# A change to a kernel

A Trainium2 kernel in raw Bass. Each change is traced through the code before it is run; then its result is given, and at the end why.

## The inputs

From the reference program:

~~~python
D_MODEL = 1024
BATCH = 1
SEQ = 2048
DEPTH = 2
DEC_BATCH = 8
DEC_SEQ = 1
PAST_LEN = 8192
PAGE_SIZE = 128
MIX_WIDTH = D_MODEL
A_HEADS = 8
A_HEAD_DIM = MIX_WIDTH // 2 // A_HEADS
A_WIDTH = A_HEADS * A_HEAD_DIM
Q_BLOCK = 128
B_GROUPS = 8
B_WIDTH = MIX_WIDTH - A_WIDTH
B_GROUP_DIM = B_WIDTH // B_GROUPS
B_CHUNK = 128
C_HEADS = 4
C_WIDTH = MIX_WIDTH
C_HEAD_DIM = C_WIDTH // C_HEADS
C_CHUNK = 128
CONV_W = 4
N_ATTN_LAYERS = (DEPTH + 1) // 2
N_MLSTM_LAYERS = DEPTH // 2
EVEN_COLS = 4 * A_WIDTH + A_HEADS + 3 * B_WIDTH
ODD_COLS = 3 * C_WIDTH + 2 * C_HEADS
EPS = 1e-6
kernel_name = "fox_gmlp_mlstm_hybrid_step"
F32 = jnp.float32
~~~

The reference program's inputs, by name, type and shape:

~~~text
x_prompt: float32 [1, 2048, 1024]
x_sample: float32 [8, 1, 1024]
cache_k: float32 [1, 640, 128, 8, 64]
cache_v: float32 [1, 640, 128, 8, 64]
cache_logf: float32 [1, 640, 128, 8]
state_c: float32 [1, 8, 4, 256, 256]
state_n: float32 [1, 8, 4, 256]
state_m: float32 [1, 8, 4]
state_conv: float32 [1, 8, 3, 1024]
page_table: int32 [8, 64]
norm_g: float32 [2, 1024]
final_g: float32 [1024]
even_w_in: float32 [1, 1024, 3592]
even_b_f: float32 [1, 8]
gmlp_ln_g: float32 [1, 512]
gmlp_ln_b: float32 [1, 512]
gmlp_w_s: float32 [1, 8, 128, 128]
gmlp_b_s: float32 [1, 8, 128]
even_w_out: float32 [1, 1024, 1024]
odd_w_in: float32 [1, 1024, 3080]
odd_b_i: float32 [1, 4]
odd_b_f: float32 [1, 4]
conv_w: float32 [1, 4, 1024]
conv_b: float32 [1, 1024]
mlstm_w_q: float32 [1, 4, 256, 256]
mlstm_w_k: float32 [1, 4, 256, 256]
mlstm_w_v: float32 [1, 4, 256, 256]
mlstm_norm_g: float32 [1, 1024]
mlstm_skip: float32 [1, 1024]
odd_w_out: float32 [1, 1024, 1024]
~~~

## The kernel

This version passes the check below. Parts that the changes do not touch are left out, as marked.

~~~python
import concourse.bass as bass
from concourse import mybir
from contextlib import ExitStack
F32 = mybir.dt.float32
BF16 = mybir.dt.bfloat16
I32 = mybir.dt.int32
ALU = mybir.AluOpType
ACT = mybir.ActivationFunctionType
AX = mybir.AxisListType
P = 128
D = 1024
KC = D // P
SEQ = 2048
NT = SEQ // P
NB = 8
PAGES = 64
N_PHYS = 640
AH, AD = 8, 64
AW = AH * AD
BW = 512
BG = 8
CH, CD = 4, 256
CW = CH * CD
# ... lines 24 to 30 left out
def wait_stage(eng, stage, tile, back=0, per_tile=1, nth=None):
    nth = per_tile if nth is None else nth
    eng.wait_ge(stage, (tile + (LEAD - back)) * per_tile + nth)
def wait_dma(eng, stage, tile, back=0, dmas=1):
# ... lines 35 to 37 left out
        self.sem, self.names = sem, names
# ... lines 39 to 42 left out
class Scope:
# ... lines 44 to 51 left out
    def sb(self, name, shape, dt=F32, side="left"):
        return self.stack.enter_context(self.nc.sbuf_tensor(f"{self.tag}_{name}", shape, dt, side=side))
    def ps(self, name, shape=(P, 512), dt=F32):
        return self.stack.enter_context(self.nc.psum_tensor(f"{self.tag}_{name}", list(shape), dt))
    def sem(self, name):
        self.taken.append(self.nc.alloc_semaphore(name=f"{self.tag}_{name}"))
        return self.taken[-1]
    def sems(self, names):
        return {n: self.sem(n) for n in names.split()}
def even_project(nc, io, keep):
    with ExitStack() as stack:
# ... lines 63 to 86 left out
        pages = s.sb("pages", [1, NB * PAGES], I32)
# ... lines 88 to 91 left out
        BANK = {"vb": PJ[0], "u": PJ[1], "zb": PJ[2], "za": PJ[3], "q": PJ[0], "k": PJ[1], "v": PJ[2]}
        SBANK = {"vb": PJ[0], "u": PJ[1], "zb": PJ[2], "za": PJ[3], "q": TR[0], "k": TR[1], "v": MX}
        w_s_in = xT[1]
        SROW = {"vb": 0, "u": 32, "zb": 64, "za": 96, "q": 0, "k": 32, "v": 64}
# ... lines 96 to 101 left out
            const = s2.sem("const")
# ... lines 103 to 229 left out
                    op = nc.tensor.transpose(TR[g // 4][:, (g % 4) * P:(g % 4 + 1) * P], w_s_in[:, g, :], keep["ident"][:])
# ... lines 231 to 233 left out
                    op = nc.tensor.transpose(TR[0][:, k * NB:(k + 1) * NB], xs[:, k * P:(k + 1) * P], keep["ident"][0:NB, 0:NB])
# ... lines 235 to 437 left out
                        op = nc.tensor.transpose(TR[k // 4][:, (k % 4) * P:(k % 4 + 1) * P], x_in[slot][:, k * P:(k + 1) * P], keep["ident"][:])
# ... lines 439 to 467 left out
def decode_softmax(nc, io, keep):
    HG = AH * PAGES
    with ExitStack() as st:
        s = Scope(nc, st, "dm")
        rows = s.sb("rows", [P, 4, D])
# ... lines 473 to 491 left out
        turned, copied = s.sem("turned"), s.sem("copied")
        scanned, shifted = s.sem("scanned"), s.sem("shifted")
        summed, biased, peaked = s.sem("summed"), s.sem("biased"), s.sem("peaked")
        peak = Chain(s.sem("peak"), "top turn_top top1 diag spread".split())
        lowered, best_step, exped = s.sem("lowered"), s.sem("best_step"), s.sem("exped")
        scores = keep["scores"]
        pair = lambda ap, i: ap[:, 2 * i:2 * i + 2]
        flat = lambda i: pair(scores, i).rearrange("p b h g -> p (b h) g")
        heads = lambda ap: ap.rearrange("p (n g) -> p n g", g=PAGES)
# ... lines 501 to 540 left out
            nc.scalar.activation(keep["negc"][:].rearrange("p t h -> p h t"), B[7][:, 0:P].rearrange("p (h t) -> p h t", t=NT), ACT.Copy, scale=-1.0).then_inc(gate.sem, 1)
# ... lines 542 to 557 left out
                                    keep["ident"][0:NB, 0:NB].unsqueeze(2).to_broadcast([NB, NB, AH]), ALU.mult).then_inc(gate.sem, 1)
# ... lines 559 to 594 left out
            nc.vector.tensor_scalar(diag[:], keep["ident"][0:NB * AH, 0:NB * AH], top1[:], None, ALU.mult).then_inc(peak.sem, 1)
# ... lines 596 to 605 left out
        def _(pe):
# ... lines 607 to 609 left out
                    op = nc.tensor.transpose(B[2 * i + h // 4][:, (h % 4) * P:(h % 4 + 1) * P], rows[:, i, h:D:AH], keep["ident"][:])
# ... lines 611 to 616 left out
                    nc.tensor.matmul(B[b][:], keep["after"][:], lf[:, b, :], start=True, stop=False)
                    nc.tensor.matmul(B[b][:], keep["ones"][:], rows[:, i, HG * j:HG * j + HG], start=False, stop=True).then_inc(summed, 1)
            turn(0)
            gate.wait(pe, "cum")
            nc.tensor.matmul(B[6][:, 0:NB * AH], keep["ones"][0:NB, :], each[:].rearrange("p b h -> p (b h)"), start=True, stop=True)
            nc.tensor.matmul(B[7][:, 0:P], keep["upto"][:], plf_h[:].rearrange("p h t -> p (h t)"), start=True, stop=False)
            nc.tensor.matmul(B[7][:, 0:P], keep["ones"][:], pincl[:], start=False, stop=True).then_inc(gate.sem, 1)
# ... lines 624 to 632 left out
            nc.tensor.transpose(B[1][0:NB * AH, 0:P], top[:], keep["ident"][:]).then_inc(peak.sem, 1)
            peak.wait(pe, "spread")
            nc.tensor.matmul(B[2][:, 0:NB * AH], keep["ones"][0:NB * AH, :], diag[:], start=True, stop=True).then_inc(peak.sem, 1)
def attend(nc, io, keep):
    with ExitStack() as st:
        s = Scope(nc, st, "at")
        w_out, w_in = keep["w_out"], keep["w_out_in"]
# ... lines 640 to 657 stand in the diff
        pc = s.sb("pc", [P, 4, P], BF16)
        sel = s.sb("sel", [P, HP, P], BF16)
# ... lines 660 to 675 stand in the diff
        x_put = [s.sem(f"x_put{i}") for i in range(2)]
        q_scored, maxed = s.sem("q_scored"), s.sem("maxed")
        lowered, limited = s.sem("lowered"), s.sem("limited")
# ... lines 679 to 687 stand in the diff
        first = [0]
        for u in range(UN):
# ... lines 690 to 696 stand in the diff
            qi, b = divmod(n - first[u], u // HP + 1)
            return u, qi, b, 512 if b < u // HP else (qi + 1) * P
        def slot2(i):
            u = unit_of[i]
            j = i - first[u]
            lo = P * max(0, j - 4 * (u // HP))
            return u, j, lo, 512 - lo
        p1_end = []
        for u in range(UN):
            window = count(u) - 1
            for n in range(count(u)):
                ahead = count(u + 1) if u + 1 < UN else 0
# ... lines 709 to 715 stand in the diff
        for k in range(TAIL):
# ... lines 717 to 768 stand in the diff
                elif hp < 3 and g + 1 < GR:
                    events = [("k", 4 * g + 2 + 2 * hp + t, 0) for t in range(2)] + events
# ... lines 771 to 777 stand in the diff
            t_end.append(len(turns))
# ... lines 779 to 789 stand in the diff
        k_turn = {a: e for e, (kind, a, _) in enumerate(turns) if kind == "k"}
        loads = [e for e, (kind, _, _) in enumerate(turns) if kind in "kqx"]
        load_no = {e: n for n, e in enumerate(loads)}
        def t_bank(e):
            return (T, Y, O, Z)[e % 4] if e < t_end[0] - 1 else T
# ... lines 795 to 797 left out
        main = st.enter_context(ExitStack())
        block = main.enter_context(nc.Block())
        early = sum(e < t_end[0] for e in loads)
# ... lines 801 to 816 stand in the diff
        @block.sync
        def _(sp):
            sp.dma_start(pages[:], io["page_table"]).then_inc(pages_in, 16)
# ... lines 820 to 834 stand in the diff
            with nc.allow_non_contiguous_dma(reason="gates are eight wide, convolution weights by channel"):
                sp.dma_start(QT[2][:, 400:464].rearrange("p (k c) -> p k c", k=KC), io["odd_w_in"][:, 3 * CW:3 * CW + 8].rearrange("(k p) c -> p k c", p=P)).then_inc(soon["gates"], 16)
                sp.dma_start(QT[2][:, 464:468], io["odd_b_i"].partition_broadcast(P)).then_inc(soon["small"], 16)
                sp.dma_start(QT[2][:, 468:472], io["odd_b_f"].partition_broadcast(P)).then_inc(soon["small"], 16)
                sp.dma_start(QT[2][:, 472:480], io["conv_b"].rearrange("(c p) -> p c", p=P)).then_inc(soon["small"], 16)
                for j in range(4):
                    sp.dma_start(QT[2][:, 480:512].rearrange("p (k j) -> p k j", k=KC)[:, :, j], io["conv_w"][j, :].rearrange("(c p) -> p c", p=P)).then_inc(soon["small"], 16)
            sp.dma_start(KT[:, 3, D:2 * D], io["norm_c"].partition_broadcast(P)).then_inc(soon["small"], 16)
        @block.gpsimd
# ... lines 844 to 849 stand in the diff
            pool.wait_ge(const, 3)
            n = 3
            for hh in range(2):
                rows = slice(64 * hh, 64 * hh + 64)
                for half in range(2):
                    nc.gpsimd.affine_select(out=m_qk[rows, half, :], in_=m_qk[rows, half, :], compare_op=ALU.is_ge, fill=NEG,
                                            base=-64 * half, pattern=[[1, P]], channel_multiplier=-1).then_inc(const, 1)
                    nc.gpsimd.affine_select(out=m_kq[rows, half, :], in_=m_kq[rows, half, :], compare_op=ALU.is_ge, fill=NEG,
                                            base=64 * half, pattern=[[-1, P]], channel_multiplier=1).then_inc(const, 1)
                    n += 2
                for hp in range(HP):
                    nc.gpsimd.affine_select(out=sel[rows, hp, :], in_=ones_bf[rows, :], compare_op=ALU.is_ge, fill=0.0,
                                            base=-3 * hp, pattern=[[0, P]], channel_multiplier=1).then_inc(const, 1)
                    n += 1
            pool.wait_ge(const, n)
            for hh in range(2):
                rows = slice(64 * hh, 64 * hh + 64)
                for hp in range(HP):
                    nc.gpsimd.affine_select(out=sel[rows, hp, :], in_=sel[rows, hp, :], compare_op=ALU.is_ge, fill=0.0,
                                            base=3 * hp + 2, pattern=[[0, P]], channel_multiplier=-1).then_inc(const, 1)
# ... lines 870 to 896 left out
        def _(act):
            def evacuate(e):
                kind, a, half = turns[e]
                T = t_bank(e)
                act.wait_ge(turned, e + 1)
                if kind == "d":
                    nc.scalar.activation(keep["s_dec"][:, 4 * a:4 * a + 4], T[:, 0:4], ACT.Copy).then_inc(evac, 1)
                elif kind == "m":
# ... lines 905 to 910 stand in the diff
                    at = slice((a % 4) * P, (a % 4 + 1) * P)
                    if kind == "x" and a // 4 >= 2 - half:
                        act.wait_ge(projected, 8 * (a // 4 - 1 + half))
                    if kind == "k":
                        dst = KT[:, :, a * P:(a + 1) * P]
                    else:
                        dst = yB[:, :, at] if half else yA[(a // 4) % 2][:, :, at]
                    nc.scalar.activation(dst, T[:].rearrange("p (k n) -> p k n", k=4), ACT.Copy).then_inc(evac, 1)
            def exp(i):
# ... lines 920 to 954 stand in the diff
                act.dma_start(V[:, 2 * k:2 * k + 2, :].rearrange("p t c -> p (t c)"), io["odd_w_in"][k * P:(k + 1) * P, 0:CW]).then_inc(soon["first"], 16)
# ... lines 956 to 963 stand in the diff
        def _(dve):
            by_pair = lambda ap: ap.rearrange("p t (b a) -> p t a b", a=2)
            c_piece = lambda n: cpc.rearrange("p t (a c) -> p t a c", a=2)[:, :, :, n:3 * HP:3]
            m_piece = lambda n: pc[:].rearrange("p t (a c) -> p t a c", a=2)[:, :, :, n]
# ... lines 968 to 980 stand in the diff
                dve.wait_ge(q_scored, 2 * (n + 1))
                if n == first[u] and u:
                    dve.wait_ge(lowered, u)
                nc.vector.tensor_reduce(mpart[:, qi, :, b], S1[:, :, 0:width], AX.X, ALU.max).then_inc(maxed, 1)
                if n + 1 == first[u + 1]:
                    limit(u)
            def limit(u):
                g = u // HP
# ... lines 989 to 1011 stand in the diff
                rows = yA[(u // HP) % 2][:, u % HP, :]
# ... lines 1013 to 1034 stand in the diff
                dve.wait_ge(projected, y + 1)
                dve.wait_ge(x_got[y % 2], 16 * (y // 2 + 1))
                nc.vector.tensor_tensor(xh[y % 2][:], xh[y % 2][:], y_bank(y), ALU.add).then_inc(h_ready, 1)
            for n in range(first[1]):
                maximum(n)
            for i in range(STEPS + TAIL):
                if i < STEPS:
# ... lines 1042 to 1054 stand in the diff
                    page_pair(k)
                for y in y_at[i]:
                    residual(y)
        @block.tensor
        def _(pe):
            halves = (slice(0, 64), slice(64, 128))
            def turn(e):
                kind, a, half = turns[e]
                T = t_bank(e)
                if t_end[0] - 1 > e >= 4:
                    pe.wait_ge(evac, e - 3)
                elif e >= 4:
                    pe.wait_ge(evac, e)
                if kind == "d":
# ... lines 1069 to 1079 stand in the diff
                        op = nc.tensor.matmul(T[:, t * P:(t + 1) * P], cpc[:, 4 * a + t, :], keep["ident_bf"][:], start=True, stop=True)
                else:
                    n = load_no[e]
# ... lines 1083 to 1091 stand in the diff
                g, hp = u // HP, u % HP
                if n == first[u]:
                    pe.wait_ge(evac, max(q_turn[u], k_turn[4 * g + 3], t_end[0] - 1 - GR) + 1)
# ... lines 1095 to 1113 left out
            def score_keys(i):
                u, j, lo, n = slot2(i)
# ... lines 1116 to 1128 left out
                for hh, rows in enumerate(halves):
                    nc.tensor.matmul(S2[:, hh, 0:n], ones_bf[rows, :], mT[u % 2][rows, lo:512],
                                     start=False, stop=True, skip_group_check=True).then_inc(k_scored, 1)
            def product(i):
                u, j, lo, n = slot2(i)
# ... lines 1134 to 1150 stand in the diff
                if y == 0:
                    pe.wait_ge(w_in, 16 * KC)
                if y % 8 == 0:
                    pe.wait_ge(gated, HP * (g + 1))
# ... lines 1155 to 1171 left out
            for i in range(STEPS):
# ... lines 1173 to 1176 left out
                here = list(range(t_end[i], t_end[i + 1]))
                for e in here:
                    if turns[e][0] != "m":
                        turn(e)
                for y in y_at[i]:
# ... lines 1182 to 1187 stand in the diff
                    if turns[e][0] == "m":
                        turn(e)
            product(STEPS - 1)
            for i in range(STEPS, STEPS + TAIL):
# ... lines 1192 to 1198 left out
        with ExitStack() as st2:
# ... lines 1200 to 1205 left out
            rows, xs, vs, own = yA[0][0:NB, 0:2, :].rearrange("p a n -> p (a n)"), yA[1][0:NB, 0:2, :].rearrange("p a n -> p (a n)"), stage[0][0:NB, :], stage[1][0:NB, :]
# ... lines 1207 to 1226 left out
                nc.vector.tensor_copy(attT, keep["s_dec"][:, 0:4 * NB].rearrange("p (b c) -> p c b", c=4)).then_inc(step.sem, 1)
                step.wait(dve, "pick")
                nc.vector.tensor_tensor(picked, Z[0:NB, 0:NB * AH].rearrange("p (b h) -> p b h", b=NB),
                                        keep["ident"][0:NB, 0:NB].unsqueeze(2).to_broadcast([NB, NB, AH]), ALU.mult).then_inc(step.sem, 1)
# ... lines 1231 to 1251 left out
                nc.tensor.matmul(Z[0:NB, 0:NB * AH], keep["ones"][:, 0:NB], keep["w_sum"][:], start=True, stop=True)
                for c in range(4):
                    op = nc.tensor.transpose(T[0:NB, c * P:(c + 1) * P], attT[:, c, :], keep["ident"][:])
# ... lines 1255 to 1257 left out
                    op = nc.tensor.transpose(Y[:, k * NB:(k + 1) * NB], rows[:, k * P:(k + 1) * P], keep["ident"][0:NB, 0:NB])
# ... lines 1259 to 1265 left out
def mlstm(nc, io, keep):
    with ExitStack() as st:
        s = Scope(nc, st, "ml")
        heads, w_xc, x, few = keep["KT_heads"], keep["V_first"][:].rearrange("p (k a) c -> p k (a c)", k=KC), keep["QT_x"], keep["QT_small"]
# ... lines 1270 to 1276 left out
        soon = keep["early"]
# ... lines 1278 to 1309 left out
            loads, const = s2.sem("loads"), s2.sem("const")
# ... lines 1311 to 1342 left out
                        sp.dma_start(w_zo[:, k, lo:lo + CW], io["odd_w_in"][k * P:(k + 1) * P, CW + lo:2 * CW + lo]).then_inc(sem, 16)
# ... lines 1344 to 1604 left out
                                op = nc.tensor.transpose(B[4 * j + h][:, (2 * e + c) * P:(2 * e + c + 1) * P], src[:, h, c, e * P:(e + 1) * P], keep["ident"][:])
# ... lines 1606 to 1620 left out
                        op = nc.tensor.transpose(B[4 + k // 4][:, (k % 4) * P:(k % 4 + 1) * P], x[:, k * P:(k + 1) * P], keep["ident"][:])
# ... lines 1622 to 1650 left out
                    nc.tensor.matmul(B[2][:, 12:16], keep["ones"][:], lf[:], start=True, stop=True)
                    nc.tensor.matmul(B[2][0:CH, 16:17], lf[:], keep["ones"][:, 0:1], start=True, stop=True).then_inc(q["p_cum"], 1)
# ... lines 1653 to 1658 left out
                    nc.tensor.transpose(B[2][0:CH, 32:32 + P], gg[:], keep["ident"][:]).then_inc(q["p_gT"], 1)
# ... lines 1660 to 1667 left out
                    nc.tensor.transpose(B[2][:, 20:24], M[:], keep["ident"][0:CH, 0:CH]).then_inc(q["p_M"], 1)
# ... lines 1669 to 1678 left out
                        op = nc.tensor.transpose(B[k // 4][:, (k % 4) * P:(k % 4 + 1) * P], cv[:, k, :], keep["ident"][:])
# ... lines 1680 to 1715 left out
        with ExitStack() as st2:
# ... lines 1717 to 1734 left out
            SLOTS = 3
            C = [w_zo[:, i, :].rearrange("p (h c v) -> p h c v", h=CH, c=2) for i in range(SLOTS)]
# ... lines 1737 to 1743 left out
            STRIP = (32, 64, 0, 0, 96, 32)
            BANK = (B[1], B[2], B[3], B[6], B[4], B[5])
# ... lines 1746 to 1756 left out
            turned, yT_ready, projected, summed = (s2.sem(i) for i in ("turned", "yT_ready", "projected", "summed"))
# ... lines 1758 to 1966 left out
                do_gate("prior", lambda: V.tensor_tensor(pr[:], lf[:], m4[:], ALU.add))
# ... lines 1968 to 2087 left out
                            op = nc.tensor.transpose(T[k // 4][:, (k % 4) * P:(k % 4 + 1) * P], y[t % 2][:, k * P:(k + 1) * P], keep["ident"][:])
# ... lines 2089 to 2151 left out
                        nc.tensor.matmul(B[3][:, 0:NB * CH], keep["ones"][0:NB, :], ad[:].rearrange("p b h -> p (b h)"), start=True, stop=True).then_inc(step.sem, 1)
# ... lines 2153 to 2158 left out
    io = {
        "x_prompt": ins["x_prompt"].rearrange("a s d -> (a s) d"),
        "x_sample": ins["x_sample"].rearrange("b a d -> (b a) d"),
        "cache_k": ins["cache_k"].rearrange("l n p h d -> (l n p) (h d)"),
        "cache_v": ins["cache_v"].rearrange("l n p h d -> (l n p) (h d)"),
        "cache_logf": ins["cache_logf"].rearrange("l n p h -> (l n) (p h)"),
# ... lines 2165 to 2249 left out
~~~

## The check

Each version is built for the chip and then run in the instruction-level simulator with its race detector on. The run must end, and the outputs must be finite and agree with the reference within bounds. A version can fail by a data race, a semaphore race, a deadlock, NaN or inf, wrong values, a read of memory that it has not written, or a refusal by the build. The simulator fills memory that was never written with NaN and refuses most reads of bytes that still belong to an earlier tile.

## Change 1, to the kernel above

~~~diff
--- before.py
+++ after.py
@@ -640,18 +640,23 @@
         HP = AH // 2
         GR = SEQ // 512
         UN = GR * HP
-        RING = 5
-        OWN = 2
+        RING = 3
+        SRING = 1
+        STAGES = 3
+        SEQS = 4
         KT, V = keep["KT_heads"], keep["V_first"]
         QT = [keep["QT_x"][:, 0:512], keep["QT_x"][:, 512:D], keep["QT_small"][:, :]]
         yA = [s.sb(f"yA{i}", [P, HP, 512]) for i in range(2)]
         yB = s.sb("yB", [P, KC - HP, 512])
         PT = [s.sb(f"PT{i}", [P, 2, 512]) for i in range(3)]
-        stage = [s.sb(f"stage{i}", [P, AW]) for i in range(4)]
+        stage = [s.sb(f"stage{i}", [P, AW]) for i in range(STAGES)]
         xh = [s.sb(f"xh{i}", [P, 512]) for i in range(2)]
         vpage = [s.sb(f"vpage{i}", [P, 2, AW]) for i in range(RING)]
+        spage = [s.sb(f"spage{i}", [P, 4, AW]) for i in range(SRING)]
+        psum = s.sb("psum", [P, 2, 512])
         acc = s.sb("acc", [P, 2, AW])
         rc = s.sb("rc", [P, 512])
+        none, pick = keep["after"][:, 0:32], keep["after"][:, 32:32 + AH]
         mT = [s.sb(f"mT{i}", [P, 512], BF16) for i in range(2)]
         cT = s.sb("cT", [P, SEQ], BF16)
         cpc = PT[0][:].rearrange("p a n -> p (a n)").bitcast(BF16).rearrange("p (t c) -> p t c", c=P)
@@ -660,16 +665,18 @@
         ones_bf = s.sb("ones_bf", [P, P], BF16)
         m_qk = s.sb("m_qk", [P, 2, P], BF16)
         m_kq = s.sb("m_kq", [P, 2, P], BF16)
-        cres = s.sb("cres", [P, NT, 2, HP])
-        mpart = s.sb("mpart", [P, 4, 2, GR])
-        nm = s.sb("nm", [P, 4, 2])
+        cres = rc[:, 0:2 * HP * NT].rearrange("p (t a c) -> p t a c", t=NT, a=2)
+        mpart = keep["after"][:, 64:64 + 8 * GR].rearrange("p (t a g) -> p t a g", t=4, a=2)
+        nm = keep["after"][:, 112:120].rearrange("p (t a) -> p t a", t=4)
         pages = s.sb("pages", [NB, PAGES], I32)
         S1 = s.ps("S1", (P, 2, 512))
         S2 = s.ps("S2", (P, 2, 512))
         O, Z, Y, T = (s.ps(n) for n in "OZYT")
-        const, c_const = s.sem("const"), s.sem("c_const")
+        const, c_const, p_const = s.sem("const"), s.sem("c_const"), s.sem("p_const")
+        sp_in = [s.sem(f"sp_in{i}") for i in range(SRING)]
+        stripped, strips_out, summed = s.sem("stripped"), s.sem("strips_out"), s.sem("summed")
         pages_in = s.sem("pages_in")
-        staged = [s.sem(f"staged{i}") for i in range(4)]
+        staged = [s.sem(f"staged{i}") for i in range(STAGES)]
         v_in = [s.sem(f"v_in{i}") for i in range(GR)]
         vp_in = [s.sem(f"vp_in{i}") for i in range(RING)]
         x_got = [s.sem(f"x_got{i}") for i in range(2)]
@@ -679,9 +686,9 @@
         c_split, w_summed = s.sem("c_split"), s.sem("w_summed")
         k_scored, exped, used = s.sem("k_scored"), s.sem("exped"), s.sem("used")
         turned, evac = s.sem("turned"), s.sem("evac")
-        o_free, z_free, inverted, gated = s.sem("o_free"), s.sem("z_free"), s.sem("inverted"), s.sem("gated")
+        o_free, inverted, gated = s.sem("o_free"), s.sem("inverted"), s.sem("gated")
         projected, h_ready = s.sem("projected"), s.sem("h_ready")
-        weighed, scaled, added = s.sem("weighed"), s.sem("scaled"), s.sem("added")
+        weighed, added = s.sem("weighed"), s.sem("added")
         def count(u):
             return 4 * (u // HP + 1)
         soon = keep["early"]
@@ -690,7 +697,7 @@
             first.append(first[-1] + count(u))
         STEPS = first[UN]
         TAIL = 8
-        USED_ALL = 2 * STEPS
+        USED_ALL = STEPS
         unit_of = [u for u in range(UN) for _ in range(count(u))]
         def slot1(n):
             u = unit_of[n]
@@ -709,7 +716,7 @@
                 p1_end.append(first[u + 1] + min(ahead, -(-(n + 1) * ahead // window)))
         y_at = [range(0) for _ in range(STEPS + TAIL)]
         for g in range(GR - 1):
-            start, room = first[4 * (g + 1)] + 3, 2 * count(4 * (g + 1)) - 3
+            start, room = first[4 * (g + 1)] + 4, 2 * count(4 * (g + 1)) - 4
             for k in range(8):
                 i = start + k * room // 8
                 y_at[i] = range(8 * g + k, 8 * g + k + 1)
@@ -717,52 +724,60 @@
             y_at[STEPS + k] = range(8 * (GR - 1) + k, 8 * (GR - 1) + k + 1)
         turns = [("k", t, 0) for t in range(4)] + [("q", u, 0) for u in range(2)] + [("c", g, 0) for g in range(GR)] + [("m", 0, 0)]
         t_end = [len(turns)]
+        PAIRS = SEQS * PAGES // 2
+        BATCHES = (NB - SEQS) * PAGES // 4
+        QUADS = PAGES // 4
+        strip_at = [None] * (STEPS + TAIL)
+        copy_at = {}
+        def p1_at(i):
+            return p1_end[i] - (p1_end[i - 1] if i else first[1]) if i < STEPS else 0
         def pe_us(i):
             if i >= STEPS:
                 return 7.2
-            n = slot2(i)[3]
-            p1 = p1_end[i] - (p1_end[i - 1] if i else first[1])
-            return (n * 2.1 + n * 3.4) / 1000 + 0.3 + 1.2 * p1 + 7.1 * len(y_at[i])
-        spare = [max(0.0, pe_us(i) - (1.2 * (p1_end[i] - (p1_end[i - 1] if i else first[1])) if i < STEPS else 0) - 0.7 * len(y_at[i]))
-                 for i in range(STEPS + TAIL)]
+            return slot2(i)[3] * 3.9 / 1000 + 0.3 + 1.2 * p1_at(i) + 7.1 * len(y_at[i]) + (strip_at[i] is not None)
+        spread = [pe_us(i) if i > 1 else 0.0 for i in range(STEPS)]
+        open_steps = [i for i in range(2, STEPS) if not y_at[i]]
+        strip_step, so_far, at = [], 0.0, 0
+        middle = []
+        for i in range(STEPS):
+            middle.append(so_far + spread[i] / 2)
+            so_far += spread[i]
+        for m in range(BATCHES):
+            want = (m + 0.5) * so_far / BATCHES
+            left = BATCHES - 1 - m
+            if m and m % QUADS == 0:
+                copy = next(i for i in range(strip_step[-1] + 1, STEPS) if 3 <= i - first[unit_of[i]])
+                copy_at[copy] = m // QUADS - 1
+                while open_steps[at] <= copy:
+                    at += 1
+            while len(open_steps) - 1 - at > left and abs(middle[open_steps[at + 1]] - want) <= abs(middle[open_steps[at]] - want):
+                at += 1
+            strip_step.append(open_steps[at])
+            strip_at[open_steps[at]] = m
+            at += 1
+        copy_at[STEPS] = NB - SEQS - 1
+        def vector_us(i):
+            add = 1.25 * slot2(i - 1)[3] / 512 if 0 < i <= STEPS else 0
+            return 1.2 * p1_at(i) + add + 0.7 * len(y_at[i])
+        spare = [max(0.0, pe_us(i) - vector_us(i)) for i in range(STEPS + TAIL)]
         total, so_far, pair_end = sum(spare[:-1]), 0.0, []
-        PAIRS = NB * PAGES // 2
         for i in range(STEPS + TAIL):
             so_far += spare[i]
             pair_end.append(min(PAIRS, round(PAIRS * so_far / total)))
         pair_step = [next(i for i in range(STEPS + TAIL) if pair_end[i] > k) for k in range(PAIRS)]
-        by_act = [k for k in range(PAIRS) if k % 4 == 2 and pair_step[k] >= 4 and k % 32]
-        act_no = {k: n for n, k in enumerate(by_act)}
-        dve_no, seen = [], 0
-        for k in range(PAIRS):
-            dve_no.append(seen)
-            seen += k % 32 != 0 and k not in act_no
-        slot_of, use_no, user_before, user_behind, last_in = [], [], [], {}, {}
-        for k in range(PAIRS):
-            mine = k in act_no
-            slot = RING - OWN + act_no[k] % OWN if mine else (k - sum(a < k for a in by_act)) % (RING - OWN)
-            slot_of.append(slot)
-            before = last_in[slot] if slot in last_in else None
-            use_no.append(0 if before is None else use_no[before] + 1)
-            user_before.append(before)
-            if before is not None:
-                user_behind[before] = k
-            last_in[slot] = k
-        fetch = sorted(range(PAIRS), key=lambda k: (-1 if user_before[k] is None else user_before[k], k))
-        scale_at = [[] for _ in range(STEPS + TAIL)]
-        at = 0
-        for k in by_act:
-            for j in range(2):
-                at = max(at, pair_step[k] - 2 + j, 0 if user_before[k] is None else pair_step[user_before[k]])
-                assert at <= pair_step[k]
-                scale_at[at].append((k, j))
-        assert all(pair_step[user_behind[k]] > pair_step[k] for k in range(31, PAIRS, 32) if k in user_behind)
+        fetch = [((pair_step[k - RING] if k >= RING else -1), 1, k) for k in range(PAIRS)]
+        fetch += [((strip_step[m - SRING] if m >= SRING else -1), 0, m) for m in range(BATCHES)]
+        fetch.sort()
+        assert all(pair_step[k + RING] > pair_step[k] for k in range(31, PAIRS, 32) if k + RING < PAIRS)
+        copy_unit = {q: unit_of[i] if i < STEPS else UN for i, q in copy_at.items()}
         done_seq = 0
         for i in range(STEPS + TAIL):
             here = []
             if i < STEPS:
                 u, j = slot2(i)[:2]
                 g, hp = u // HP, u % HP
+                if u and j == 1:
+                    here.append(("z", u - 1, 0))
                 events = [("q", u + 2, 0)] if u + 2 < UN else []
                 if hp == 0:
                     events = [("x", 4 * g + t, 0) for t in range(4)] + events
@@ -771,7 +786,11 @@
                 if hp >= 2:
                     events = events + [("x", 4 * g + 2 * hp - 4 + t, 1) for t in range(2)]
                 here += events[j * len(events) // count(u):(j + 1) * len(events) // count(u)]
-            while done_seq < NB and i and pair_end[i - 1] >= 32 * (done_seq + 1):
+            if i == STEPS:
+                here.append(("z", UN - 1, 0))
+            if i - 1 in copy_at:
+                here.append(("p", copy_at[i - 1], 0))
+            while done_seq < SEQS and i and pair_end[i - 1] >= 32 * (done_seq + 1):
                 here.append(("d", done_seq, 0))
                 done_seq += 1
             turns += here
@@ -779,11 +798,13 @@
             if i < STEPS and i + 1 == first[unit_of[i] + 1] and unit_of[i] + 1 < UN:
                 turns.append(("m", unit_of[i] + 1, 0))
                 t_end[-1] = len(turns)
-        while done_seq < NB:
+        while done_seq < SEQS:
             turns.append(("d", done_seq, 0))
             done_seq += 1
         TE = len(turns)
         d_turn = {a: e for e, (kind, a, _) in enumerate(turns) if kind == "d"}
+        p_turn = {a: e for e, (kind, a, _) in enumerate(turns) if kind == "p"}
+        z_turn = {a: e for e, (kind, a, _) in enumerate(turns) if kind == "z"}
         m_turn = {a: e for e, (kind, a, _) in enumerate(turns) if kind == "m"}
         x_turn = {(a, h): e for e, (kind, a, h) in enumerate(turns) if kind == "x"}
         q_turn = {a: e for e, (kind, a, _) in enumerate(turns) if kind == "q"}
@@ -801,16 +822,16 @@
         first_in = [s.sem(f"first_in{n}") for n in range(early)]
         def stage_in(eng, n):
             kind, t, half = turns[loads[n]]
-            landed = first_in[n] if n < early else staged[n % 4]
-            if n >= 4:
-                eng.wait_ge(turned, loads[n - 4] + 1)
+            landed = first_in[n] if n < early else staged[n % STAGES]
+            if n >= STAGES:
+                eng.wait_ge(turned, loads[n - STAGES] + 1)
             if kind == "q":
                 g, hp = t // HP, t % HP
-                eng.dma_start(stage[n % 4][:].rearrange("p (t c) -> p t c", t=4),
+                eng.dma_start(stage[n % STAGES][:].rearrange("p (t c) -> p t c", t=4),
                               io["q_prompt"][512 * g:512 * g + 512, P * hp:P * hp + P].rearrange("(t p) c -> p t c", p=P)).then_inc(landed, 16)
             else:
                 source = {"k": io["k_prompt"], "x": io["mix_scratch"][:, AW * half:AW * half + AW]}[kind]
-                eng.dma_start(stage[n % 4][:], source[t * P:(t + 1) * P, :]).then_inc(landed, 16)
+                eng.dma_start(stage[n % STAGES][:], source[t * P:(t + 1) * P, :]).then_inc(landed, 16)
         last_y = [0]
         for i in range(STEPS + TAIL):
             last_y.append(last_y[-1] + len(y_at[i]))
@@ -820,15 +841,22 @@
             for n in range(early):
                 stage_in(sp, n)
             sp.wait_ge(pages_in, 16)
-            for k in fetch:
-                before = user_before[k]
-                if before is not None:
-                    sp.wait_ge(added, before + 1)
-                    if before % 32 == 31:
-                        sp.wait_ge(turned, d_turn[before // 32] + 1)
-                for j in range(2):
-                    page = sp.value_load(pages[k // 32:k // 32 + 1, 2 * (k % 32) + j:2 * (k % 32) + j + 1], min_val=0, max_val=N_PHYS - 1)
-                    sp.dma_start(vpage[slot_of[k]][:, j, :], io["cache_v"][bass.ds(page * P, P), :]).then_inc(vp_in[slot_of[k]], 16)
+            for _, by_vector, k in fetch:
+                if by_vector:
+                    if k >= RING:
+                        sp.wait_ge(added, k - RING + 1)
+                        if (k - RING) % 32 == 31:
+                            sp.wait_ge(turned, d_turn[(k - RING) // 32] + 1)
+                    for j in range(2):
+                        page = sp.value_load(pages[k // 32:k // 32 + 1, 2 * (k % 32) + j:2 * (k % 32) + j + 1], min_val=0, max_val=N_PHYS - 1)
+                        sp.dma_start(vpage[k % RING][:, j, :], io["cache_v"][bass.ds(page * P, P), :]).then_inc(vp_in[k % RING], 16)
+                else:
+                    b, at = SEQS + k // QUADS, 4 * (k % QUADS)
+                    if k >= SRING:
+                        sp.wait_ge(stripped, k - SRING + 1)
+                    for j in range(4):
+                        page = sp.value_load(pages[b:b + 1, at + j:at + j + 1], min_val=0, max_val=N_PHYS - 1)
+                        sp.dma_start(spage[k % SRING][:, j, :], io["cache_v"][bass.ds(page * P, P), :]).then_inc(sp_in[k % SRING], 16)
             sp.wait_ge(used, USED_ALL)
             sp.dma_start(keep["QT_x"][:], io["h1"][0:P, :]).then_inc(soon["x"], 16)
             sp.dma_start(KT[:, 3, 0:D], io["norm_g"][1, :].partition_broadcast(P)).then_inc(soon["g_row"], 16)
@@ -844,6 +872,19 @@
         def _(pool):
             nc.gpsimd.memset(cpc, 0.0).then_inc(c_const, 1)
             nc.gpsimd.memset(pc[:], 0.0).then_inc(c_const, 1)
+            nc.gpsimd.memset(none, 0.0).then_inc(p_const, 1)
+            nc.gpsimd.memset(pick, 1.0).then_inc(p_const, 1)
+            pool.wait_ge(p_const, 2)
+            for strip in range(4):
+                rows = slice(32 * strip, 32 * strip + 32)
+                nc.gpsimd.affine_select(out=pick[rows, :], in_=pick[rows, :], compare_op=ALU.is_ge, fill=0.0,
+                                        base=0, pattern=[[-1, AH]], channel_multiplier=1).then_inc(p_const, 1)
+            pool.wait_ge(p_const, 6)
+            for strip in range(4):
+                rows = slice(32 * strip, 32 * strip + 32)
+                nc.gpsimd.affine_select(out=pick[rows, :], in_=pick[rows, :], compare_op=ALU.is_ge, fill=0.0,
+                                        base=0, pattern=[[1, AH]], channel_multiplier=-1).then_inc(p_const, 1)
+            pool.wait_ge(p_const, 10)
             nc.gpsimd.memset(ones_bf[:], 1.0).then_inc(const, 1)
             nc.gpsimd.memset(m_qk[:], 0.0).then_inc(const, 1)
             nc.gpsimd.memset(m_kq[:], 0.0).then_inc(const, 1)
@@ -905,6 +946,20 @@
                     nc.scalar.activation(mT[a % 2][:], T[:], ACT.Copy).then_inc(evac, 1)
                 elif kind == "q":
                     nc.scalar.activation(QT[a % 3][:], T[:], ACT.Copy).then_inc(evac, 1)
+                elif kind == "p":
+                    b = SEQS + a
+                    spread = T[:, 0:AH].rearrange("p (c j) -> p c j", j=2)
+                    nc.scalar.activation(keep["s_dec"][0:64, 4 * b:4 * b + 4], spread[0:64, :, 0], ACT.Copy)
+                    nc.scalar.activation(keep["s_dec"][64:128, 4 * b:4 * b + 4], spread[64:128, :, 1], ACT.Copy).then_inc(evac, 1)
+                elif kind == "z":
+                    if a:
+                        act.wait_ge(gated, a)
+                    for q, u in copy_unit.items():
+                        if u == a:
+                            act.wait_ge(turned, p_turn[q] + 1)
+                    nc.scalar.activation(rc[:], T[:], ACT.Ln).then_inc(evac, 1)
+                    act.wait_ge(evac, e + 1)
+                    nc.scalar.activation(rc[:], rc[:], ACT.Exp, scale=-1.0).then_inc(inverted, 1)
                 elif kind == "c":
                     nc.scalar.activation(cT[:, 512 * a:512 * a + 512], T[:], ACT.Copy).then_inc(evac, 1)
                 else:
@@ -920,35 +975,23 @@
                 u, j, lo, n = slot2(i)
                 act.wait_ge(k_scored, 2 * (i + 1))
                 if i >= 3:
-                    act.wait_ge(used, 2 * (i - 2))
+                    act.wait_ge(used, i - 2)
+                    act.wait_ge(summed, i - 2 + (slot2(i - 3)[1] == 0))
                 for hh in range(2):
                     h = 2 * (u % HP) + hh
                     nc.scalar.activation(PT[i % 3][:, hh, 0:n], S2[:, hh, 0:n], ACT.Exp, bias=keep["negc"][:, j, h:h + 1]).then_inc(exped, 1)
-            def invert(u):
-                act.wait_ge(used, 2 * first[u + 1])
-                if u:
-                    act.wait_ge(gated, u)
-                nc.scalar.activation(rc[:], Z[:], ACT.Ln).then_inc(z_free, 1)
-                act.wait_ge(z_free, u + 1)
-                nc.scalar.activation(rc[:], rc[:], ACT.Exp, scale=-1.0).then_inc(inverted, 1)
-            def scale_page(k, j):
-                act.wait_ge(vp_in[slot_of[k]], 32 * (use_no[k] + 1))
-                for h in range(AH):
-                    part = vpage[slot_of[k]][:, j, h * AD:(h + 1) * AD]
-                    p = 2 * (k % 32) + j
-                    op = nc.scalar.activation(part, part, ACT.Copy, scale=keep["scores"][:, k // 32, h, p:p + 1])
-                op.then_inc(scaled, 1)
+            def strips(q):
+                act.wait_ge(stripped, QUADS * (q + 1))
+                act.wait_ge(gated, copy_unit[q])
+                nc.scalar.activation(rc[:], Z[:], ACT.Copy).then_inc(strips_out, 1)
             for e in range(t_end[0]):
                 evacuate(e)
             for i in range(STEPS):
-                if i > 1 and i - 1 == first[unit_of[i - 1]]:
-                    invert(unit_of[i - 1] - 1)
+                if i in copy_at:
+                    strips(copy_at[i])
                 exp(i)
                 for e in range(t_end[i], t_end[i + 1]):
                     evacuate(e)
-                for k, j in scale_at[i]:
-                    scale_page(k, j)
-            invert(UN - 1)
             for n, name in enumerate(("w_q", "w_k", "w_v")):
                 act.dma_start(KT[:, n, :].rearrange("p (h c e) -> p h c e", h=CH, c=2), io[name].rearrange("h (c p) e -> p h c e", p=P)).then_inc(soon["heads"], 16)
             for k in range(KC):
@@ -956,8 +999,8 @@
             for i in range(STEPS, STEPS + TAIL):
                 for e in range(t_end[i], t_end[i + 1]):
                     evacuate(e)
-                for k, j in scale_at[i]:
-                    scale_page(k, j)
+                if i in copy_at:
+                    strips(copy_at[i])
             for e in range(t_end[STEPS + TAIL], TE):
                 evacuate(e)
         @block.vector
@@ -968,13 +1011,13 @@
             dve.wait_ge(c_const, 2)
             nc.vector.tensor_copy(c_piece(0), by_pair(keep["negc"][:])).then_inc(c_split, 1)
             dve.wait_ge(c_split, 1)
-            nc.vector.tensor_tensor(cres[:], by_pair(keep["negc"][:]), c_piece(0), ALU.subtract).then_inc(c_split, 1)
+            nc.vector.tensor_tensor(cres, by_pair(keep["negc"][:]), c_piece(0), ALU.subtract).then_inc(c_split, 1)
             dve.wait_ge(c_split, 2)
-            nc.vector.tensor_copy(c_piece(1), cres[:]).then_inc(c_split, 1)
+            nc.vector.tensor_copy(c_piece(1), cres).then_inc(c_split, 1)
             dve.wait_ge(c_split, 3)
-            nc.vector.tensor_tensor(cres[:], cres[:], c_piece(1), ALU.subtract).then_inc(c_split, 1)
+            nc.vector.tensor_tensor(cres, cres, c_piece(1), ALU.subtract).then_inc(c_split, 1)
             dve.wait_ge(c_split, 4)
-            nc.vector.tensor_copy(c_piece(2), cres[:]).then_inc(c_split, 1)
+            nc.vector.tensor_copy(c_piece(2), cres).then_inc(c_split, 1)
             nc.vector.tensor_reduce(keep["w_sum"][:], keep["scores"][:].rearrange("p b h g -> p (b h) g"), AX.X, ALU.add).then_inc(w_summed, 1)
             def maximum(n):
                 u, qi, b, width = slot1(n)
@@ -989,23 +1032,23 @@
                 dve.wait_ge(maxed, first[u + 1])
                 if u:
                     dve.wait_ge(limited, 5 * u)
-                nc.vector.tensor_reduce(nm[:], mpart[:, :, :, 0:g + 1], AX.X, ALU.max, negate=True).then_inc(lowered, 1)
+                nc.vector.tensor_reduce(nm, mpart[:, :, :, 0:g + 1], AX.X, ALU.max, negate=True).then_inc(lowered, 1)
                 dve.wait_ge(lowered, u + 1)
                 if u:
                     dve.wait_ge(turned, m_turn[u - 1] + 1)
-                nc.vector.tensor_copy(m_piece(0), nm[:]).then_inc(limited, 1)
+                nc.vector.tensor_copy(m_piece(0), nm).then_inc(limited, 1)
                 dve.wait_ge(limited, 5 * u + 1)
-                nc.vector.tensor_tensor(nm[:], nm[:], m_piece(0), ALU.subtract).then_inc(limited, 1)
+                nc.vector.tensor_tensor(nm, nm, m_piece(0), ALU.subtract).then_inc(limited, 1)
                 dve.wait_ge(limited, 5 * u + 2)
-                nc.vector.tensor_copy(m_piece(1), nm[:]).then_inc(limited, 1)
+                nc.vector.tensor_copy(m_piece(1), nm).then_inc(limited, 1)
                 dve.wait_ge(limited, 5 * u + 3)
-                nc.vector.tensor_tensor(nm[:], nm[:], m_piece(1), ALU.subtract).then_inc(limited, 1)
+                nc.vector.tensor_tensor(nm, nm, m_piece(1), ALU.subtract).then_inc(limited, 1)
                 dve.wait_ge(limited, 5 * u + 4)
-                nc.vector.tensor_copy(m_piece(2), nm[:]).then_inc(limited, 1)
+                nc.vector.tensor_copy(m_piece(2), nm).then_inc(limited, 1)
             def gate(u):
                 g, hp = u // HP, u % HP
                 rows = yA[g % 2][:, hp, :]
-                dve.wait_ge(used, 2 * first[u + 1])
+                dve.wait_ge(used, first[u + 1])
                 dve.wait_ge(evac, x_turn[4 * g + 3, 0] + 1)
                 nc.vector.scalar_tensor_tensor(rows, O[:], 0.5, rows, ALU.mult, ALU.mult).then_inc(o_free, 1)
             def normalise(u):
@@ -1013,22 +1056,36 @@
                 dve.wait_ge(o_free, u + 1)
                 dve.wait_ge(inverted, u + 1)
                 nc.vector.tensor_tensor(rows, rows, rc[:], ALU.mult).then_inc(gated, 1)
+            def add_weights(i):
+                u, j, lo, n = slot2(i)
+                if j == 0:
+                    return
+                if j == 1 and u:
+                    dve.wait_ge(turned, z_turn[u - 1] + 1)
+                dve.wait_ge(exped, 2 * (i + 1))
+                now = PT[i % 3]
+                if j > 1:
+                    dve.wait_ge(summed, i)
+                    nc.vector.tensor_tensor(psum[:, :, lo:512], psum[:, :, lo:512], now[:, :, 0:n], ALU.add).then_inc(summed, 1)
+                elif lo:
+                    nc.vector.tensor_copy(psum[:, :, 0:lo], PT[(i - 1) % 3][:, :, 0:lo]).then_inc(summed, 1)
+                    nc.vector.tensor_tensor(psum[:, :, lo:512], PT[(i - 1) % 3][:, :, lo:512], now[:, :, 0:n], ALU.add).then_inc(summed, 1)
+                else:
+                    for hh in range(2):
+                        nc.vector.tensor_tensor(psum[:, hh, :], PT[(i - 1) % 3][:, hh, :], now[:, hh, :], ALU.add).then_inc(summed, 1)
             def page_pair(k):
                 b = k // 32
                 w = keep["scores"][:, b, :, 2 * (k % 32):2 * (k % 32) + 2].rearrange("p h j -> p j h").unsqueeze(3).to_broadcast([P, 2, AH, AD])
                 split = lambda ap: ap.rearrange("p j (h d) -> p j h d", h=AH)
-                here = vpage[slot_of[k]][:]
-                dve.wait_ge(vp_in[slot_of[k]], 32 * (use_no[k] + 1))
+                here = vpage[k % RING][:]
+                dve.wait_ge(vp_in[k % RING], 32 * (k // RING + 1))
                 if k % 32 == 0:
                     if b:
                         dve.wait_ge(added, k)
                     nc.vector.tensor_tensor(split(acc[:]), split(here), w, ALU.mult).then_inc(added, 1)
                 else:
-                    if k in act_no:
-                        dve.wait_ge(scaled, 2 * (act_no[k] + 1))
-                    else:
-                        nc.vector.tensor_tensor(split(here), split(here), w, ALU.mult).then_inc(weighed, 1)
-                        dve.wait_ge(weighed, dve_no[k] + 1)
+                    nc.vector.tensor_tensor(split(here), split(here), w, ALU.mult).then_inc(weighed, 1)
+                    dve.wait_ge(weighed, k - b)
                     dve.wait_ge(added, k)
                     nc.vector.tensor_tensor(here if k % 32 == 31 else acc[:], acc[:], here, ALU.add).then_inc(added, 1)
             def residual(y):
@@ -1042,13 +1099,16 @@
                     todo = list(range(p1_end[i - 1] if i else first[1], p1_end[i]))
                     for n in todo[:1]:
                         maximum(n)
+                    if i:
+                        add_weights(i - 1)
                     if i and i == first[unit_of[i]]:
                         gate(unit_of[i] - 1)
-                    if i > 1 and i - 1 == first[unit_of[i - 1]]:
-                        normalise(unit_of[i - 1] - 1)
+                    if i > 2 and i - 2 == first[unit_of[i - 2]]:
+                        normalise(unit_of[i - 2] - 1)
                     for n in todo[1:]:
                         maximum(n)
                 elif i == STEPS:
+                    add_weights(STEPS - 1)
                     gate(UN - 1)
                     normalise(UN - 1)
                 for k in range(pair_end[i - 1] if i else 0, pair_end[i]):
@@ -1069,11 +1129,20 @@
                     pe.wait_ge(added, 32 * (a + 1))
                     for c in range(4):
                         for j in range(2):
-                            op = nc.tensor.matmul(T[:, c:c + 1], vpage[slot_of[32 * a + 31]][:, j, c * P:(c + 1) * P], keep["ones"][:, 0:1], start=j == 0, stop=j == 1, skip_group_check=True)
+                            op = nc.tensor.matmul(T[:, c:c + 1], vpage[(32 * a + 31) % RING][:, j, c * P:(c + 1) * P], keep["ones"][:, 0:1], start=j == 0, stop=j == 1, skip_group_check=True)
                 elif kind == "m":
                     pe.wait_ge(limited, 5 * (a + 1))
                     for t in range(4):
                         op = nc.tensor.matmul(T[:, t * P:(t + 1) * P], pc[:, t, :], keep["ident_bf"][:], start=True, stop=True)
+                elif kind == "p":
+                    pe.wait_ge(p_const, 10)
+                    pe.wait_ge(strips_out, a + 1)
+                    for c in range(4):
+                        op = nc.tensor.matmul(T[:, 2 * c:2 * c + 2], rc[:, c * P:(c + 1) * P], pick[:, 2 * c:2 * c + 2], start=True, stop=True)
+                elif kind == "z":
+                    pe.wait_ge(summed, first[a + 1])
+                    for hh, rows in enumerate(halves):
+                        op = nc.tensor.matmul(T[rows, :], keep["ones"][:, 0:AD], psum[:, hh, :], start=True, stop=True, skip_group_check=True)
                 elif kind == "c":
                     pe.wait_ge(c_split, 5)
                     for t in range(4):
@@ -1083,9 +1152,9 @@
                     if n < early:
                         pe.wait_ge(first_in[n], 16)
                     else:
-                        pe.wait_ge(staged[n % 4], 16 * len(range(early + (n - early) % 4, n + 1, 4)))
+                        pe.wait_ge(staged[n % STAGES], 16 * len(range(early + (n - early) % STAGES, n + 1, STAGES)))
                     for c in range(4):
-                        op = nc.tensor.transpose(T[:, c * P:(c + 1) * P], stage[n % 4][:, c * P:(c + 1) * P], keep["ident"][:])
+                        op = nc.tensor.transpose(T[:, c * P:(c + 1) * P], stage[n % STAGES][:, c * P:(c + 1) * P], keep["ident"][:])
                 op.then_inc(turned, 1)
             def score_queries(n):
                 u, qi, b, width = slot1(n)
@@ -1134,17 +1203,28 @@
                 hp = u % HP
                 if j == 0 and u:
                     pe.wait_ge(o_free, u)
-                    pe.wait_ge(z_free, u)
                 if j % 4 == 0 and u % HP == 0:
                     pe.wait_ge(v_in[j // 4], 16)
                 pe.wait_ge(exped, 2 * (i + 1))
                 last = j == count(u) - 1
                 for hh, rows in enumerate(halves):
                     h = 2 * hp + hh
-                    nc.tensor.matmul(O[rows, lo:512], V[:, j, h * AD:(h + 1) * AD], PT[i % 3][:, hh, 0:n], start=j == 0, stop=last, skip_group_check=True)
-                for hh, rows in enumerate(halves):
-                    nc.tensor.matmul(Z[rows, lo:512], keep["ones"][:, 0:AD], PT[i % 3][:, hh, 0:n], start=j == 0, stop=last,
-                                     skip_group_check=True).then_inc(used, 1)
+                    op = nc.tensor.matmul(O[rows, lo:512], V[:, j, h * AD:(h + 1) * AD], PT[i % 3][:, hh, 0:n], start=j == 0, stop=last, skip_group_check=True)
+                op.then_inc(used, 1)
+            def page_strips(m):
+                b, at = SEQS + m // QUADS, 4 * (m % QUADS)
+                if m == 0:
+                    pe.wait_ge(p_const, 10)
+                    for strip in range(4):
+                        nc.tensor.matmul(Z[32 * strip:32 * strip + 32, :], none, keep["scores"][:, 0, :, :].rearrange("p h g -> p (h g)"),
+                                         start=True, stop=True, skip_group_check=True)
+                elif m % QUADS == 0:
+                    pe.wait_ge(strips_out, m // QUADS)
+                pe.wait_ge(sp_in[m % SRING], 64 * (m // SRING + 1))
+                for strip in range(4):
+                    op = nc.tensor.matmul(Z[32 * strip:32 * strip + AH, :], keep["scores"][:, b, :, at + strip], spage[m % SRING][:, strip, :],
+                                          start=m % QUADS == 0, stop=m % QUADS == QUADS - 1, skip_group_check=True)
+                op.then_inc(stripped, 1)
             def project(y):
                 t, m = y // 2, y % 2
                 g = t // 4
@@ -1182,6 +1262,8 @@
                     project(y)
                 if i:
                     product(i - 1)
+                if strip_at[i] is not None:
+                    page_strips(strip_at[i])
                 for n in todo[1:]:
                     score_queries(n)
                 for e in here:
~~~

### Trace

1. The diff, hunk by hunk.
- Buffers: RING 5→3; new `spage` (1 slot, 4 pages), `psum`, STAGES 3. `none`, `pick`, `mpart` and `nm` move into `keep["after"]`, and `cres` moves into `rc`.
- Semaphores: `p_const`, `sp_in`, `stripped`, `strips_out`, `summed` are added; `z_free` and `scaled` go. USED_ALL is halved.
- Schedule: `strip_at`, `copy_at`, turns "z" and "p", a sorted `fetch`.
- Sync queue: page loads for both rings.
- GpSimd: builds `none` and `pick`.
- ScalarE: new evacuations "p" and "z"; `invert` and `scale_page` are removed; `strips` is added; the exp waits are rewritten.
- VectorE: `add_weights`, later `normalise`, `page_pair` without ScalarE's share.
- TensorE: "p" and "z" turns, `product` without Z, `page_strips`.

2. Space: removed are one stage (2048), two vpage slots (8192), cres 512, mpart 128, nm 32, in all 10912 B. Added are spage 8192 and psum 4096, in all 12288. Growth is 1376 B per partition; the total cannot be formed from the printed lines.

3. Is `keep["after"]` free? Its printed reader is the `decode_softmax` matmul, an earlier phase. Columns 0:32, 32:40, 64:96 and 112:120 are disjoint. `p_const` runs 2, 6, 10, each waited in turn. The selects leave pick[p,h]=1 where p mod 32 = h. TensorE waits for 10. Closed.

4. Do the `summed` counts hold? Per unit: j=0 gives 0, j=1 gives 2 (both branches), each later j gives 1, so count(u) in all. After step x with j≥1 the value is x+1. `pe.wait_ge(summed, first[a + 1])` for "z" is then exact. exp(i) reuses the slot of x=i-3 and waits i-2, or i-1 when that j was 0, because `add_weights(x+1)` reads it. For g=0, j=1, lo=128 the copy fills 0:128 and the add fills 128:512, so psum is fully written. Its rewrite waits on `z_turn[u - 1]`. Closed by those lines.

5. Who owns `rc`? The "z" evacuation of a waits `gated` ≥ a and the "p" turns of unit a; `strips(q)` waits `gated` ≥ copy_unit, and each copy step before STEPS lies at least 3 into its unit, while `normalise` of the previous unit runs at 2 in. The early `cres` reads end at `c_split` 5, which TensorE awaits before the "c" turns. No overlap remains.

6. Z during strips: the first batch zeroes all four quadrants with `none`, then rows 32s..32s+7 accumulate with start on m%16==0. The Trainium skill's PSUM page says a `first_mm` clears bits over bank × quadrant and leaves unwritten data alone, so rows 8..31 keep zero and the four quadrants are independent. The next sequence waits `strips_out`; ScalarE waits `stripped` 16(q+1). The early use of Z as a turn bank is covered, since turn 10 waits evac 10. Values: out column 2c+j holds head 2c+j, and rows 0:64 take j=0, rows 64:128 j=1, as the d layout needs.

7. Page counts: `weighed` k-b is right, for k=33, b=1: 32 increments. vp_in 32(k//3+1) and sp_in 64(m+1) match two and four DMAs. STEPS = 4(4+8+12+16) = 160, BATCHES 64, PAIRS 128.

8. Can the sync queue deadlock? Items are sorted by release step, strips first. A strip item released at s needs TensorE's step s, which relies on VectorE only up to its work before the pairs of s. The item behind pair 31 needs the d turn of step s+1, and the assert puts its own use later than s. No cycle shows. The TensorE tail order (z before project 24) and the GpSimd load queue are left out.

9. Removed block: `invert(u)` held `act.wait_ge(used, 2 * first[u + 1])`. `invert(UN - 1)` stood directly before ScalarE's DMAs into KT and V, so those DMAs began only after every product had finished. It is gone, and nothing stands between the STEPS loop and `act.dma_start(KT[:, n, :]...` and `act.dma_start(V[:, 2 * k:2 * k + 2, :]...`. What does ScalarE know at that point?

10. The last loop trip, i=159: exp(159) waits k_scored 320, `used` ≥ 157 and `summed` ≥ 157. `used` 157 covers product(156). k_scored 320 comes from score_keys(159) in TensorE's step 159, after product(157) of step 158; the Trainium skill's TensorE page says matmuls start and complete in program order, so product(157) is covered too. KT is therefore safe: score_keys(159) is its last reader.

11. V is another matter. Unit 15 has count 16, first 144, so product(158) reads V[:, 14] and product(159) reads V[:, 15]. product(158) is issued in step 159 after the turns, and product(159) after the loop, needing exped 320, which exp(159) itself produces. Evacuations in step 159 wait on `turned`, issued before product(158). The "z" turn of unit 15 and `strips` at STEPS come after the DMAs on ScalarE. At k=7 the DMA writes V[:, 14:16] with no wait on `used`.

12. Could another queue order it? USED_ALL is waited by the sync engine, before its own DMAs. The DMA is issued by ScalarE, whose queue does not wait on the sync engine. So the write of V[:, 14:16] and the reads by product(158) and product(159) have no edge between them. It is unordered on every schedule.

13. Weighing: counts, rings, PSUM use and `rc` close; hidden tail order and space are possibilities only. The lost `used` wait leaves a DMA write unordered with matmul reads of V, which the race detector should report; stale or new weights would otherwise give wrong values. The forecast is a data race.

Verdict before the run: it fails with a data race (chance of passing: 6 in 100).

### Result

The version failed with a data race.

~~~text
RaceCondition: Single-core race (core 0)
WRITE(kv_V_first) without proper synchronization with prior op READ(kv_V_first) which is PE instruction #4376, but this WRITE is only synchronized with PE instructions through #4375. The current op is SDMA packets on HWDGE queue of Activation (qActDynamicHW) engines 0,1,2,3,4,5,6,7,8,9,10,11,12,13,14,15 (#65 on engine 0).
Prior Instruction I-20007 :  PE Matmult wait:S[at_exped]>=318 out=[dt.float32@at_O_set+256:[[512, 64], [1, 256]]] in=[dt.float32@at_PT2_set:[[1024, 128], [1, 256]], dt.float32@kv_V_first_set+7552:[[8192, 128], [1, 64]]] start_tensor_calc=False stop_tensor_calc=False tile_size=(128, 64) tile_position=(0, 0) 
Current Instruction I-14347 : ACT DMACopy out=[dt.float32@kv_V_first_set+7168:[[8192, 128], [1, 1024]]] in=[dt.float32@in_odd_w_in_dram_set+2759680:[[3080, 128], [1, 1024]]] queue=qActDynamicHW mode=Copy oob_is_err=True cce_op=AluOpType.bypass single_packet=False ant_dge_precooked=True  update:S[early_first]+=16
~~~

## Trying a fix

Steps 9 to 12 found this fault. PE #4376 is `product(158)`, hh=0: `at_exped` 318 = 2·159, and V offset 7552 = 14·512 + 6·64. The Activation write starts at 7168 = 14·512, so it is the k=7 load into V[:, 14:16]. The repair restores the lost wait on `used`, now 160, ahead of both DMA loops.

~~~diff
--- before.py
+++ after.py
@@ -993,4 +993,5 @@
                 for e in range(t_end[i], t_end[i + 1]):
                     evacuate(e)
+            act.wait_ge(used, USED_ALL)
             for n, name in enumerate(("w_q", "w_k", "w_v")):
                 act.dma_start(KT[:, n, :].rearrange("p (h c e) -> p h c e", h=CH, c=2), io[name].rearrange("h (c p) e -> p h c e", p=P)).then_inc(soon["heads"], 16)
~~~

`used` reaches 160 only after product(159), so every read of V precedes the weight loads. No cycle arises from the printed lines: product(159) needs `exped` 320, and exp(159) and the evacuations of step 159 stand before the new wait; the last "z" evacuation comes after it and product(159) does not need it. Space is unchanged. The left-out TensorE tail, which must turn "z" before project(24), and later use of keep["after"] remain as risks. Chance of passing: 83 in 100.

The patched version passed the check.

The run confirms that the wait for `used` 160 closes the fault in the simulator; the patched version was not run on a chip. It cures the fault, at the place where the removed wait stood. It gives up an overlap: the KT loads and the V loads of k=0 to 6, which were already ordered, now wait too. By the printed waits, the same line inside the V loop, for k=7, would be narrower; no run tested that.

## Why change 1 failed

The rule that decides the case: a DMA that reuses a buffer, read by another engine, must be ordered after the buffer's last readers, here by the waits on its issuing queue, directly or through the program order of the engine that those waits name. It comes from the code's waits and the message. In the kernel before the change, `invert(UN - 1)` stood just before these loads, and its `act.wait_ge(used, 2 * first[u + 1])` covered every product. The Trainium skill's overview calls unsynchronised concurrent access to one memory a real hazard, so a chip could also read the new weights as V.

The trace in hindsight. The forecast was right, and by the true cause. Step 9 found the lost wait, and steps 10 to 12 decided the case by counting what ScalarE still knew. Step 8 left the TensorE tail order and the GpSimd load queue open, and step 2 could form no space total. The patched version keeps all three as they were and passed, so none of them fails the build or this simulator run.

To carry over. When a change deletes a helper that runs just before a DMA reusing a buffer, check which wait in it ordered that DMA after the buffer's last readers, and count what the remaining waits on the issuing queue still cover.
